# A change to a kernel

A Trainium2 kernel in raw Bass. Each change is traced through the code before it is run; then its result is given, and at the end why.

## The inputs

From the reference program:

~~~python
D_MODEL = 1024
BATCH = 1
SEQ = 256
DEPTH = 2
N_A_LAYERS = DEPTH // 2
N_B_LAYERS = DEPTH - N_A_LAYERS
A_HEADS = 8
A_HEAD_DIM = 128
A_WIDTH = A_HEADS * A_HEAD_DIM
A_CONV = 4
A_CHUNK = 64
B_HEADS = 16
B_GROUPS = 2
B_HPG = B_HEADS // B_GROUPS
B_HEAD_DIM = 64
B_WIDTH = B_HEADS * B_HEAD_DIM
N_BRANCH = 3
L_CMP = 32
CMP_STRIDE = 16
CMP_HIDDEN = 256
L_SLC = 64
N_SEL = 16
WINDOW = 512
Q_BLOCK = 64
NUM_BUCKETS = 32
MAX_DISTANCE = 128
EPS = 1e-6
NEG_INF = -1e30
SEL_BOOST = 1e9
CHUNK = 64
N_MIXERS = 2
N_SB_LAYERS = (DEPTH + 1) // 2
N_RG_LAYERS = DEPTH // 2
SB_HEADS = 16
SB_HEAD_DIM = D_MODEL // SB_HEADS
Q_BLOCK_2 = 128
RG_WIDTH = D_MODEL
RG_BLOCKS = 16
RG_BLOCK_DIM = RG_WIDTH // RG_BLOCKS
RG_CONV = 4
RG_C = 8.0
D_FF = 4 * D_MODEL
_drawn_inputs = setup_inputs
def setup_inputs(seed=0):
    out = dict(first_inputs(seed))
    for name, value in second_inputs(seed + 1).items():
        if name != "x":
            out[name + "_2"] = value
    return out
def setup_inputs(seed=0):
    import zlib
    import numpy as np
    out = dict(_drawn_inputs(seed))
    spreads = {}
    factors = {'rel_bias': 4.528,
     'ada_b': 2.994,
     'norm_g': 6.985,
     'a_onorm_g': 8.0,
     'kv_norm_g': 8.0,
     'cmp_pos_k': 8.0,
     'cmp_pos_v': 8.0,
     'cmp_k_w1': 4.197,
     'cmp_k_w2': 4.169,
     'norm_mix_2': 5.027,
     'norm_mlp_2': 3.659,
     'rg_conv_b_2': 5.342,
     'rg_b_a_2': 64.0,
     'rg_b_x_2': 49.05,
     'norm_final_2': 7.561}
    for name, (base, spread) in spreads.items():
        noise = np.random.default_rng([zlib.crc32(name.encode()), seed]).standard_normal(out[name].shape)
        drawn = base * np.exp(spread * noise) if base else spread * noise
        out[name] = __import__('jax').numpy.asarray(drawn.astype(out[name].dtype))
    for name, factor in factors.items():
        out[name] = (out[name] * factor).astype(out[name].dtype)
    return out
~~~

## The kernel

This version passes the check below. Parts that the changes do not touch are left out, as marked.

~~~python
from contextlib import ExitStack
import numpy as np
import concourse.bass as bass
from concourse import mybir
F32 = mybir.dt.float32
F32R = mybir.dt.float32r
BF16 = mybir.dt.bfloat16
ALU = mybir.AluOpType
ACT = mybir.ActivationFunctionType
AX = mybir.AxisListType.X
P = 128
T = 256
MT = T // P
D = 1024
KC = D // P
# ... lines 16 to 21 left out
CONV = 4
BH, BG, HD = 16, 2, 64
# ... lines 24 to 26 left out
NCMP = (T - L_CMP) // CMP_STRIDE + 1
# ... lines 28 to 91 left out
def weight_blocks(I):
    out = []
    def rows(name, w, cols, k0, nk, kind="mm"):
        src = w.rearrange("(c p) n -> p c n", p=P)[:, k0:k0 + nk, cols]
        out.append((kind, name, src, nk, src.shape[2]))
    def ada(layer, n, halves=(0, 1)):
        for half in halves:
            rows(f"ada{layer}", I["ada_w"][layer], slice(n * 512, (n + 1) * 512), 4 * half, 4, "ada")
    def token_major(name, w, cols):
        for half in range(2):
            rows(name, w, cols, 4 * half, 4)
    def out_half(name, w, half):
        for n in range(2):
            rows(name, w, slice(n * 512, (n + 1) * 512), 4 * half, 4)
# ... lines 106 to 121 left out
    for n in range(3):
        feature_major("kv", I["kv_w"], n * 256)
    b_in = I["b_in_w"][0]
# ... lines 125 to 127 left out
    for w in ("cmp_k_w1", "cmp_v_w1"):
        for half in range(2):
            rows(w, I[w], slice(0, CMP_HID), 8 * half, 8)
    for j, n in enumerate(Z_ORDER):
        token_major("b_z", b_in, slice(D + n * 512, D + (n + 1) * 512))
        if j < 4:
            ada(1, 4 + j // 2, halves=(j % 2,))
    for n in range(2):
        token_major("b_out", I["b_out_w"][0], slice(n * 512, (n + 1) * 512))
    qkv = I["sb_w_qkv_2"][0]
    for n in SB_FIRST:
        feature_major("sb_qk", qkv, n * 256)
    token_major("sb_v", qkv, slice(2 * D, 2 * D + 512))
    for n in SB_LATER[0:2]:
        feature_major("sb_qk2", qkv, n * 256)
    token_major("sb_v2", qkv, slice(2 * D + 512, 3 * D))
    for n in SB_LATER[2:4]:
        feature_major("sb_qk3", qkv, n * 256)
    for half in range(2):
        out_half("sb_o", I["sb_w_o_2"][0], half)
    def mlp(layer):
        up = I["mlp_w1_2"][layer]
        down = I["mlp_w2_2"][layer].rearrange("(c p) n -> p c n", p=P)
        for g in range(NFFG + 1):
            if g < NFFG:
                for n in range(2):
                    feature_major(f"up{layer}", up, g * FFG + n * 256)
            if g >= 1:
                for n in range(2):
                    c0 = (g - 1) * 4 + 2 * n
                    out.append(("mm", f"down{layer}", down[:, c0:c0 + 2, :], 2, D))
# ... lines 159 to 166 stand in the diff
class Chain:
    def __init__(self, eng, sem):
        self.eng, self.sem, self.n = eng, sem, 0
    def mark(self, ins):
        ins.then_inc(self.sem, 1)
        self.n += 1
    def settle(self):
        self.eng.wait_ge(self.sem, self.n)
    def link(self, ins):
        self.mark(ins)
        self.settle()
def build(nc, I, O):
    blocks = weight_blocks(I)
    mm_raw = [b for b, (kind, *_) in enumerate(blocks) if kind == "mm"]
    ada_raw = [b for b, (kind, *_) in enumerate(blocks) if kind == "ada"]
    mm_of = {b: m for m, b in enumerate(mm_raw)}
    ada_of = {b: a for a, b in enumerate(ada_raw)}
    first_mm, last_mm = {}, {}
# ... lines 185 to 187 left out
    with ExitStack() as ctx:
# ... lines 189 to 197 left out
        S = Semaphores()
        G = [ctx.enter_context(nc.psum_tensor(f"G{i}", [P, 512], F32)) for i in range(4)]
        TB = [ctx.enter_context(nc.psum_tensor(f"T{i}", [P, 512], F32)) for i in range(2)]
        X = [ctx.enter_context(nc.psum_tensor(f"X{i}", [P, 512], F32)) for i in range(2)]
# ... lines 202 to 206 left out
        hT_hi = sb("hT_hi", [P, KC, T], F32R)
        hT_lo = sb("hT_lo", [P, KC, T], F32R)
# ... lines 209 to 227 left out
        def param(name):
            at, n = PARAM[name]
            return params[:, at:at + n]
# ... lines 231 to 310 left out
        with ExitStack() as second:
# ... lines 312 to 314 left out
            uT_hi = [ssb(f"uT_hi{i}", [P, 4, T], F32R) for i in range(2)]
            uT_lo = [ssb(f"uT_lo{i}", [P, 4, T], F32R) for i in range(2)]
# ... lines 317 to 330 left out
            with ExitStack() as rg_stage:
# ... lines 332 to 334 left out
                gT = rsb("gT", [P, KC, T])
                xp2 = [rsb(f"xp2{i}", [P, 2, T + CONV - 1]) for i in range(2)]
                xc = rsb("xc", [P, KC, T])
# ... lines 338 to 340 left out
                den = rsb("den", [P, KC, T])
# ... lines 342 to 348 left out
        sq = [t.rearrange("p (h t) -> p h t", h=AH)
              for t in (osb[:, :, :].rearrange("p m d -> p (m d)"), ada_acc[:, 0:2 * D])]
        vT = xn[:, :, :].rearrange("p m d -> p (m d)").rearrange("p (h t) -> p h t", h=AH)
        block = ctx.enter_context(nc.Block())
        TR = {"h0": 0, "y0": 1, "kv": 2, "h1": 3, "y1": 4, "sb": 5, "m0": 6, "rg": 7, "m1": 8}
        XN = {"h0": 2, "y0": 4, "h1": 6, "y1": 8}
        XR = {r: 4 * r for r in range(1, 8)}
# ... lines 356 to 362 stand in the diff
        def sb_dst(f):
            n = (SB_FIRST + SB_LATER)[f]
            return (qS if n < 4 else kS)[:, 2 * (n % 4):2 * (n % 4) + 2, :], HD ** -0.5 if n < 4 else 1.0
        def o2_chunk(t, k):
            return t[k // 4][:, k % 4, :]
        def sz_of(j, t):
            n = Z_ORDER[j]
            return sz[:, t, n // 2, (n % 2) * 512:(n % 2 + 1) * 512]
        X_OF = {"kv": 1, "sb": 2, "m0": 4, "rg": 5, "m1": 6}
        X_BANK = {"kv": TB + G[0:2], "sb": TB + G[2:4], "m0": [X[0], G[0], G[1], TB[0]], "rg": TB + [G[0], G[2]], "m1": TB + G[0:2]}
        RSTD = {"kv": 3, "sb": 4, "sb2": 5, "m0": 6, "rg": 7, "m1": 8}
        gain_cols = {"kv": "kv_g", "m0": "mlp0", "rg": "mix1", "m1": "mlp1"}
        def gain(call, k):
            if call == "sb":
                return fg_mix[:, k:k + 1]
            return param(gain_cols[call])[:, k:k + 1]
        def slot_view(t, b):
            _, _, _, nk, n = blocks[b]
# ... lines 381 to 385 left out
        def branch_sum(eng, ch, j):
# ... lines 387 to 391 left out
            ch.settle()
            for q in range(MT):
                ch.mark(eng.tensor_tensor(xn[:, q, cs], sz[:, q, 1, cs], sz[:, q, 2, cs], ALU.add))
        def add_compressed(eng, q, cs):
            return eng.tensor_tensor(xn[:, q, cs], xn[:, q, cs], sz[:, q, 0, cs], ALU.add)
        @block.sync
        def _(sp):
            sp.dma_start(params[:, :], I["params"]).then_inc(S["params_in"], 16)
            for b, (kind, _, src, nk, n) in enumerate(blocks):
# ... lines 401 to 407 left out
                sp.dma_start(slot_view(raw[s], b), src).then_inc(S[f"raw_in{s}"], 16)
# ... lines 409 to 413 left out
        def _(pool):
            ch = Chain(pool, S["pool_own"])
            pool.dma_start(hot[:, :], I["hot"]).then_inc(S["hot_in"], 16)
            for i in range(3):
                pool.dma_start(rb32[i * BUCKETS:(i + 1) * BUCKETS, :], I["rel_bias"]).then_inc(S["rb_in"], 16)
            pool.dma_start(rbx[3 * BUCKETS:HOT_ROWS, :], I["neg_row"]).then_inc(S["hot_in"], 16)
            pool.wait_ge(S["ada_used"], 6)
            pool.dma_start(sb_mask[:, :], I["sb_mask"]).then_inc(S["mask_in"], 16)
            for i in range(2):
                pool.dma_start(gate_bc[i][:, :], I["ada_b"][i, 2 * D:3 * D].partition_broadcast(P)).then_inc(S["rows_in"], 16)
            pool.dma_start(final_bc[:, :], I["final_g"].partition_broadcast(P)).then_inc(S["rows_in"], 16)
            pool.dma_start(fg_col[:, :], I["final_g"].rearrange("(c p) -> p c", p=P),
                           allow_slow_non_contiguous=True).then_inc(S["rows_in"], 16)
            def ada_add(a):
# ... lines 428 to 434 left out
                acc = ada_acc[:, col:col + 512]
# ... lines 436 to 463 left out
            pool.dma_start(rep[:, :], I["rep"]).then_inc(S["cmp_in"], 16)
            for i, w in enumerate(("cmp_k_w2", "cmp_v_w2")):
                pool.dma_start(cw2[i][:, :, :], I[w].rearrange("(j p) d -> p j d", p=P)).then_inc(S["cmp_in"], 16)
# ... lines 467 to 481 left out
            pool.dma_start(nf_bc[:, :], I["norm_final_2"].partition_broadcast(P)).then_inc(S["nf_in"], 16)
# ... lines 483 to 485 left out
            for i, w in enumerate(("rg_w_a_2", "rg_w_x_2")):
                src = I[w][0].rearrange("(c two) i j -> two i c j", two=2)
                for half in range(2):
                    hp = slice(half * 64, half * 64 + 64)
                    pool.dma_start(wbd[i][hp, :, hp], src[half]).then_inc(S["wbd_in"], 16)
            for c in range(4):
                sl2 = slice(2 * c, 2 * c + 2)
                pool.wait_ge(S["rg_sig"], c + 1)
                nc.gpsimd.tensor_tensor(ii[:, sl2, :], ii[:, sl2, :], xc[:, sl2, :], ALU.mult).then_inc(S["rg_ix"], 1)
        @block.scalar
        def _(act):
            ch = Chain(act, S["act_own"])
            def split_hi(m):
# ... lines 499 to 502 left out
                if m >= SPLIT_SLOTS:
                    act.wait_ge(S["w_used"], m - SPLIT_SLOTS + 1)
                s = m % SPLIT_SLOTS
                nk, w = blocks[b][3:5]
                nc.scalar.activation(w_hi[s][:, 0:nk * w], raw[b % RAW_SLOTS][:, 0:nk * w], ACT.Copy).then_inc(S["w_hi"], 1)
            def log_exp_tables():
                act.preload_act_table_set("natural_log_exp_and_others")
            def square_sum(src, dst, total):
                ch.mark(nc.scalar.activation(dst, src, ACT.Square, accum_out=total))
            def root(dst, first_half, second_half, power=-0.5):
                ch.settle()
                ch.link(nc.scalar.activation(ss_half[:, :], first_half, ACT.Identity, scale=1.0 / D, bias=eps_col))
                for m in range(MT):
                    ch.mark(nc.scalar.activation(lnss[:, m:m + 1], second_half[:, m:m + 1], ACT.Ln, scale=1.0 / D,
                                                 bias=ss_half[:, m:m + 1]))
                ch.settle()
                return nc.scalar.activation(dst, lnss[:, :], ACT.Exp, scale=power)
            def norm_stats(r):
# ... lines 521 to 523 left out
                for i, (m, half) in enumerate([(0, 0), (0, 1), (1, 0), (1, 1)]):
# ... lines 525 to 528 left out
                    if half == 0:
                        ch.mark(nc.scalar.activation(ss_half[:, m:m + 1], ss[:, 0, m:m + 1], ACT.Identity, scale=1.0 / D,
                                                     bias=eps_col))
                    else:
                        ch.link(nc.scalar.activation(lnss[:, m:m + 1], ss[:, 1, m:m + 1], ACT.Ln, scale=1.0 / D,
                                                     bias=ss_half[:, m:m + 1]))
                        nc.scalar.activation(rstd[:, m:m + 1], lnss[:, m:m + 1], ACT.Exp, scale=-0.5).then_inc(S["rstd"], 1)
# ... lines 536 to 540 left out
            def x_hi(call, half):
                for g in (2 * half, 2 * half + 1):
                    act.wait_ge(S["tr_done"], 4 * TR[call] + g + 1)
                    for c in range(2):
                        k = 2 * g + c
                        ins = nc.scalar.activation(hT_hi[:, k, :], X_BANK[call][g][:, c * T:(c + 1) * T], ACT.Copy,
                                                   scale=gain(call, k))
                    ins.then_inc(S["hT_hi"], 1)
            def transposed_hi(call, scale=None, shifted=None, after=None):
# ... lines 550 to 553 left out
                for g in range(4):
# ... lines 555 to 559 left out
                    else:
                        for c in range(2):
                            k = 2 * g + c
                            src = bank[:, c * T:(c + 1) * T]
                            if shifted is None:
                                ins = nc.scalar.activation(hT_hi[:, k, :], src, ACT.Copy, scale=scale(k))
                            else:
                                ins = nc.scalar.activation(hT_hi[:, k, :], src, ACT.Identity,
                                                           scale=mod_scale[shifted][:, k:k + 1],
                                                           bias=mod_shift[shifted][:, k:k + 1])
# ... lines 570 to 634 left out
            nc.scalar.activation(lnn[:, :, :, :].rearrange("p a m h -> p (a m h)"), TB[0][:, 0:32], ACT.Ln,
                                 bias=eps_col).then_inc(S["lnn"], 1)
# ... lines 637 to 645 left out
                    act.wait_ge(S["tile0"], n + 1)
# ... lines 647 to 723 left out
            def split_for(m):
                split_hi(m + 2)
# ... lines 726 to 743 left out
            f0 = 12
            split_for(m0)
            act.wait_ge(S["kv_raw"], 1)
            for i in range(2):
                for g in range(BG):
                    src = tpair[0][g * HD:(g + 1) * HD, i, :]
# ... lines 750 to 754 left out
            for br in range(2):
                act.wait_ge(S["kv_raw"], 2 + br)
                bank = X[(f0 + 1 + br) % 2]
                for m in range(MT):
                    ins = nc.scalar.activation(vtok[br][:, m, :], bank[:, T + m * P:T + (m + 1) * P], ACT.Copy,
                                               scale=rstd[:, m:m + 1])
# ... lines 761 to 781 left out
            f0 = 15
# ... lines 783 to 794 left out
            for b in range(Z_TANH):
                if b == 1:
                    act.wait_ge(S["cmp_T"], 1)
                    for i in range(2):
                        nc.scalar.activation(hid[i][:, :, :], TB[i][:, 0:2 * BG * NCMP].rearrange("p (j n) -> p j n", j=2),
                                             ACT.Copy).then_inc(S["cmp_hid"], 1)
                if b == 2:
# ... lines 802 to 807 left out
                    nc.scalar.activation(vc[:, :, :], TB[1][0:NCMP, 0:BG * HD].rearrange("p (g d) -> p g d", g=BG),
                                         ACT.Copy).then_inc(S["cmp_v"], 1)
                m = first_mm["b_z"] + 2 * b
                split_for(m)
                act.wait_ge(S["w_used"], m + 2)
# ... lines 813 to 819 left out
            def head_exp(h):
                act.wait_ge(S["nmx"], h + 1)
                for br in range(2):
                    for q in range(MT):
                        i = 2 * br + q
                        sl_ = slice(0, P) if q == 0 else slice(P, 3 * P)
                        ins = nc.scalar.activation(pr[h % 2][:, br, sl_], pr[h % 2][:, br, sl_], ACT.Exp,
                                                   bias=nmx[:, h % 2, i:i + 1], accum_out=esum[:, h, br, q:q + 1])
# ... lines 828 to 830 left out
            def z_tanh(i):
                j, t = Z_TANH + i // 2, i % 2
                if t == 0:
                    act.wait_ge(S["tile0"], 4 + j + 1)
                else:
                    act.wait_ge(S["w_used"], first_mm["b_z"] + 2 * j + 2)
                nc.scalar.activation(sz_of(j, t), G[2 + t][:, :], ACT.Tanh, scale=0.5).then_inc(S["tanh"], 1)
# ... lines 838 to 844 left out
            for h in range(BH):
# ... lines 846 to 850 left out
                nc.scalar.activation(pT[h % 2][:, 0, :], TB[0][:, 0:384], ACT.Copy).then_inc(S["pT0"], 1)
# ... lines 852 to 858 left out
                if h == 12:
                    act.wait_ge(S["c_tr"], 1)
                    nc.scalar.activation(pcT, G[2][0:8 * NCMP, :], ACT.Copy).then_inc(S["c_trs"], 1)
# ... lines 862 to 867 left out
            for n in range(2):
                if n == 1:
                    split_for(m + 2)
                    act.wait_ge(S["w_used"], m + 3)
                    x_hi("sb", 0)
                    split_for(m + 3)
                    act.wait_ge(S["w_used"], m + 4)
# ... lines 875 to 886 left out
            nc.scalar.activation(r_row[:, :], TB[0][:, 0:T], ACT.Copy).then_inc(S["r_row_sb"], 1)
            for f in range(4):
                split_for(first_mm["sb_qk"] + f)
            def sb_values(b, t):
# ... lines 891 to 893 left out
                else:
                    act.wait_ge(S["w_used"], last_mm[stage] + 1)
                nc.scalar.activation(vS[:, t, b * 512:(b + 1) * 512], G[2 + t][:, :], ACT.Copy,
                                     scale=r_sb[:, t:t + 1]).then_inc(S["tm_out"], 1)
            def z_softplus(h):
                act.wait_ge(S["z_min"], h + 1)
                ch.link(nc.scalar.activation(es[h % 2][:, :, :], es[h % 2][:, :, :], ACT.Exp))
                nc.scalar.activation(es[h % 2][:, :, :], es[h % 2][:, :, :], ACT.Ln, bias=one_col).then_inc(S["z_ln"], 1)
            def z_hi(h):
# ... lines 903 to 905 left out
                nc.scalar.activation(es_hi[h % 2][:, :, :], es[h % 2][:, :, :], ACT.Copy).then_inc(S["z_hi"], 1)
# ... lines 907 to 939 left out
            def mlp_act(layer, f0):
                log_exp_tables()
                x_turn(f"m{layer}", ("sb_o", "rg_o")[layer])
                root(rstd_sq[:, :], ss[:, 0, :], ss[:, 1, :], power=-1.0).then_inc(S["rstd"], 1)
                mu = first_mm[f"up{layer}"]
                for g in range(NFFG + 1):
                    if g < NFFG:
                        m = mu if g == 0 else mu + 2 + 4 * (g - 1)
                        for n_ in range(2):
                            b = 2 * g + n_
                            act.wait_ge(S["w_used"], m + n_ + 1)
                            if b >= 2:
                                act.wait_ge(S["u_lo"], 2 * NFFG * layer + b - 1)
                            nc.scalar.activation(ur[b % 2][:, :, :], X[(f0 + b) % 2][:, :].rearrange("p (c t) -> p c t", c=2),
                                                 ACT.Relu).then_inc(S["fm_out"], 1)
                            split_for(m + n_)
                            act.wait_ge(S["fm_out"], f0 + b + 1)
                            if g >= 2 and n_ == 0:
                                act.wait_ge(S["w_used"], mu + 2 + 4 * (g - 1))
                            nc.scalar.activation(uT_hi[g % 2][:, 2 * n_:2 * n_ + 2, :], ur[b % 2][:, :, :],
# ... lines 960 to 966 left out
            log_exp_tables()
            half_stats("rg", 0)
            x_hi("rg", 0)
            split_for(last_mm["down0"])
            x_hi("rg", 1)
            half_stats("rg", 1)
            root(rstd[:, :], ss[:, 0, :], ss[:, 1, :]).then_inc(S["rstd"], 1)
            act.wait_ge(S["r_row"], 3)
            nc.scalar.activation(r_row[:, :], TB[0][:, 0:T], ACT.Copy).then_inc(S["r_row_sb"], 1)
            act.wait_ge(S["lam_min"], 1)
# ... lines 977 to 984 stand in the diff
                    for dst, bank, b in ((rr, G[c % 2], "rg_ba"), (ii, G[2 + c % 2], "rg_bx")):
                        ins = nc.scalar.activation(dst[:, k, :], bank[:, (k % 2) * T:(k % 2 + 1) * T], ACT.Sigmoid,
                                                   bias=param(b)[:, k:k + 1])
                        if (k, b) != (2 * c + 1, "rg_bx"):
                            ch.mark(ins)
                ins.then_inc(S["rg_sig"], 1)
                act.wait_ge(S["rg_sig"], c + 1)
                ch.settle()
                act.wait_ge(S["lam8"], 2)
                for k in (2 * c, 2 * c + 1):
                    ch.mark(nc.scalar.activation(th[:, k, :], rr[:, k, :], ACT.Tanh, scale=sl8[:, k:k + 1]))
            def rg_logs(c):
                sl2 = slice(2 * c, 2 * c + 2)
                ch.settle()
                nc.scalar.activation(den[:, sl2, :], th[:, sl2, :], ACT.Ln, bias=one_col).then_inc(S["rg_logs"], 1)
                act.wait_ge(S["rg_logs"], 2 * c + 1)
                nc.scalar.activation(th[:, sl2, :], th[:, sl2, :], ACT.Ln, scale=2.0, bias=const("tiny"))\
                    .then_inc(S["rg_logs"], 1)
                for k in (2 * c, 2 * c + 1):
                    ch.mark(nc.scalar.activation(rr[:, k, :], rr[:, k, :], ACT.Exp, scale=nsl8[:, k:k + 1]))
            def rg_root(c):
                sl2 = slice(2 * c, 2 * c + 2)
                act.wait_ge(S["rg_diff"], c + 1)
                ch.settle()
                nc.scalar.activation(th[:, sl2, :], th[:, sl2, :], ACT.Exp, scale=0.5).then_inc(S["rg_mult"], 1)
            for f in range(3):
                rg_block(f)
            rg_sigmoids(0)
            rg_block(3)
            rg_sigmoids(1)
            rg_block(4)
            rg_sigmoids(2)
# ... lines 1017 to 1037 stand in the diff
        def _(dve):
            ch = Chain(dve, S["dve_own"])
            a_next = [0]
            def split_lo(m):
                if m >= len(mm_raw):
                    return
                b = mm_raw[m]
                while a_next[0] < len(ada_raw) and ada_raw[a_next[0]] < b:
# ... lines 1046 to 1052 left out
                nc.vector.tensor_tensor(w_lo[s][:, 0:nk * w], raw[b % RAW_SLOTS][:, 0:nk * w],
                                        w_hi[s][:, 0:nk * w].bitcast(F32), ALU.subtract).then_inc(S["w_split"], 1)
            def ada_sum():
# ... lines 1056 to 1061 left out
                acc = ada_acc[:, col:col + 512]
                if a == 20:
                    dve.wait_ge(S["gate_rows"], 2)
                for c in range(4):
                    k = 4 * (a % 2) + c
                    if k == 0:
                        ins = nc.vector.tensor_scalar(acc, w[:, c, :], csil[:, k:k + 1], None, ALU.mult)
                    else:
                        if c == 0:
                            dve.wait_ge(S["ada_used"], a)
                        ins = nc.vector.scalar_tensor_tensor(acc, w[:, c, :], csil[:, k:k + 1], acc, ALU.mult, ALU.add)
# ... lines 1073 to 1080 left out
            def modulation(layer):
# ... lines 1082 to 1085 left out
                nc.vector.scalar_tensor_tensor(mod_scale[layer][:, :], mod_tmp[:, :], 1.0, param(f"norm_g{layer}"),
                                               ALU.add, ALU.mult).then_inc(S["mod"], 1)
                dve.wait_ge(S["mod"], layer + 1)
            def transposed_lo(call, scale=None):
                for g in range(4):
                    j = 4 * TR[call] + g
                    dve.wait_ge(S["hT_hi"], j + 1)
# ... lines 1093 to 1102 left out
                    ins.then_inc(S["hT_lo"], 1)
            def shifted_lo(call, layer):
                for g in range(4):
                    dve.wait_ge(S["hT_hi"], 4 * TR[call] + g + 1)
# ... lines 1107 to 1112 left out
                    nc.vector.tensor_tensor(hT_lo[:, 2 * g:2 * g + 2, :], tpair[g % 2][:, :, :],
                                            hT_hi[:, 2 * g:2 * g + 2, :].bitcast(F32), ALU.subtract)\
                        .then_inc(S["hT_lo"], 1)
            for i in range(2):
                nc.vector.memset(xpad[i][:, :, 0:CONV - 1], 0.0).then_inc(S["xpad_zero"], 1)
# ... lines 1118 to 1153 left out
            wconv = param("a_conv").rearrange("p (k c) -> p k c", k=CONV)
            def norm_factors():
# ... lines 1156 to 1158 left out
                nc.vector.scalar_tensor_tensor(cj[:, :, :], lnk, 0.5, gcs[:, 0:2, :], ALU.mult, ALU.add).then_inc(S["ge"], 1)
                ch.link(nc.vector.scalar_tensor_tensor(ge[:, :, :], lnk, -0.5, gcs[:, 0:2, :], ALU.mult, ALU.add))
                nc.vector.tensor_tensor(ge[:, :, :], ge[:, :, :], basp[:, :, 0:8], ALU.subtract).then_inc(S["ge"], 1)
                dve.wait_ge(S["ge"], 2)
                nc.vector.tensor_tensor(kdec[:, :], gcs[:, 2, :], cj[:, 0, :], ALU.subtract).then_inc(S["ge"], 1)
            for f in range(12):
# ... lines 1165 to 1168 left out
                dve.wait_ge(S["fm_out"], f + 1)
                if f >= 2:
                    dve.wait_ge(S["conv_silu"], f - 1)
                for k in range(CONV):
                    for c in range(2):
                        acc = cacc[f % 2][:, c, :]
                        src = xpad[f % 2][:, c, k:k + T]
# ... lines 1176 to 1200 left out
            def gate_row_0(i):
# ... lines 1202 to 1204 left out
                nc.vector.tensor_tensor(gate_bc[0][:, cs], X[1][:, :], gate_bc[0][:, cs], ALU.add).then_inc(S["gate_sb"], 1)
            def y0_lo(half):
                for g in (2 * half, 2 * half + 1):
                    dve.wait_ge(S["hT_hi"], 4 * TR["y0"] + g + 1)
                    nc.vector.scalar_tensor_tensor(hT_lo[:, 2 * g:2 * g + 2, :],
                                                   Y0_BANK[g][:, :].rearrange("p (c t) -> p c t", c=2), param("onorm"),
                                                   hT_hi[:, 2 * g:2 * g + 2, :].bitcast(F32), ALU.mult, ALU.subtract)\
                        .then_inc(S["hT_lo"], 1)
# ... lines 1213 to 1328 left out
            def split_for(m):
                split_lo(m + 2)
# ... lines 1331 to 1343 left out
                        dve.wait_ge(S["tile0"], pair + 1)
# ... lines 1345 to 1384 left out
            for i, w in enumerate(("pos_k", "pos_v")):
                for g in range(BG):
                    base = tok2[i][:, g, :]
                    for c in range(0, 16, 8):
                        src = base[:, 2 * c:2 * c + 16 * NCMP].rearrange("p (n x) -> p x n", x=16)[:, 0:16:2, :]
# ... lines 1390 to 1431 left out
            def gated_heads(h2):
                dve.wait_ge(S["o_head"], 2 * h2 + 2)
                for q in range(MT):
                    src = X[h2 % 2][:, :].rearrange("p (h b q d) -> p q b h d", h=2, b=2, q=MT)[:, q]
# ... lines 1436 to 1455 left out
            def c_scores():
                dve.wait_ge(S["c_score"], 2)
                for q in range(MT):
                    for odd in range(2):
                        src = G[2 + odd][:, q * 8 * NCMP:(q + 1) * 8 * NCMP].rearrange("p (h n) -> p h n", h=8)
# ... lines 1461 to 1489 left out
            def y1_lo(half):
                for g in (2 * half, 2 * half + 1):
                    dve.wait_ge(S["hT_hi"], 4 * TR["y1"] + g + 1)
                    nc.vector.tensor_tensor(hT_lo[:, 2 * g:2 * g + 2, :], Y1_BANK[g][:, :].rearrange("p (c t) -> p c t", c=2),
                                            hT_hi[:, 2 * g:2 * g + 2, :].bitcast(F32), ALU.subtract).then_inc(S["hT_lo"], 1)
# ... lines 1495 to 1557 left out
            def sb_read(f):
                if f < 4:
                    dve.wait_ge(S["w_used"], first_mm["sb_qk"] + f + 1)
                else:
                    dve.wait_ge(S["w_used"], first_mm[("sb_qk2", "sb_qk3")[f // 2 - 2]] + f % 2 + 1)
                bank = X[(19 + f) % 2] if f < 4 else G[2 + f % 2]
                dst, scale = sb_dst(f)
                nc.vector.scalar_tensor_tensor(dst, bank[:, :].rearrange("p (c t) -> p c t", c=2), scale,
                                               r_row[:, :].unsqueeze(1).to_broadcast([P, 2, T]),
                                               ALU.mult, ALU.mult).then_inc(S["fm_out"], 1)
# ... lines 1568 to 1580 left out
            def z_low(h):
                dve.wait_ge(S["z_hi"], h + 1)
                nc.vector.tensor_tensor(es_lo[h % 2][:, :, :], es[h % 2][:, :, :], es_hi[h % 2][:, :, :].bitcast(F32),
                                        ALU.subtract).then_inc(S["z_lo"], 1)
# ... lines 1585 to 1610 left out
            def mlp_dve(layer):
                f0 = 27 + 24 * layer
                mu = first_mm[f"up{layer}"]
                for g in range(NFFG + 1):
                    if g < NFFG:
                        m = mu if g == 0 else mu + 2 + 4 * (g - 1)
                        for n_ in range(2):
# ... lines 1618 to 1620 left out
                            dve.wait_ge(S["fm_out"], f0 + b + 1)
# ... lines 1622 to 1633 left out
                for i in range(4):
# ... lines 1635 to 1637 left out
                    else:
                        dve.wait_ge(S["w_used"], last_mm[f"down{layer}"] + 1)
                    cs = slice(n_ * 512, (n_ + 1) * 512)
                    nc.vector.scalar_tensor_tensor(xres[:, m, cs], G[2 * m + n_][:, :], rstd_sq[:, m:m + 1], xres[:, m, cs],
                                                   ALU.mult, ALU.add).then_inc(S["x_ready"], 1)
# ... lines 1643 to 1647 left out
            for i in range(2):
                nc.vector.memset(xp2[i][:, :, 0:CONV - 1], 0.0).then_inc(S["xp2_zero"], 1)
            ch.mark(nc.vector.tensor_scalar(nsl8[:, :], param("lam"), -1.0, None, ALU.mult))
            ch.settle()
# ... lines 1652 to 1657 left out
            dve.wait_ge(S["r_row_sb"], 3)
            wconv = param("rg_conv").rearrange("p (k c) -> p k c", k=CONV)
            f0 = 27 + 16
            def scaled(f):
                dve.wait_ge(S["w_used"], first_mm["rg_in"] + f + 1)
                dst = xp2[f % 2][:, :, CONV - 1:T + CONV - 1] if f < 4 else gT[:, 2 * (f - 4):2 * (f - 4) + 2, :]
                nc.vector.tensor_tensor(dst, X[(f0 + f) % 2][:, :].rearrange("p (c t) -> p c t", c=2),
# ... lines 1665 to 1680 stand in the diff
                        ch.settle()
                ins.then_inc(S["rg_conv"], 1)
            def rg_diff(c):
                sl2 = slice(2 * c, 2 * c + 2)
                dve.wait_ge(S["rg_logs"], 2 * c + 2)
                nc.vector.tensor_tensor(th[:, sl2, :], th[:, sl2, :], den[:, sl2, :], ALU.subtract).then_inc(S["rg_diff"], 1)
            def rg_scan(c):
                sl2 = slice(2 * c, 2 * c + 2)
                dve.wait_ge(S["rg_mult"], c + 1)
                dve.wait_ge(S["rg_ix"], c + 1)
                ch.link(nc.vector.tensor_tensor(ii[:, sl2, :], ii[:, sl2, :], th[:, sl2, :], ALU.mult))
                for k in (2 * c, 2 * c + 1):
                    ch.mark(nc.vector.tensor_tensor_scan(den[:, k, :], rr[:, k, :], ii[:, k, :], 0.0, ALU.mult, ALU.add))
# ... lines 1694 to 1723 stand in the diff
            for m in range(MT):
                dve.wait_ge(S["rstd"], RSTD["m1"] + m + 1)
                nc.vector.scalar_tensor_tensor(xn[:, m, :], xres[:, m, :], rstd[:, m:m + 1], nf_bc[:, :], ALU.mult, ALU.mult)\
                    .then_inc(S["out_ready"], 1)
        @block.tensor
        def _(pe):
            taken = [0]
# ... lines 1731 to 1733 left out
            def passes(out, lhs, rhs, first, last, shared=False):
                (lh, ll), (rh, rl) = lhs, rhs
                dt32(out, lh, rh, start=first, stop=False, skip_group_check=shared)
                dt32(out, lh, rl, start=False, stop=False, skip_group_check=shared)
                return dt32(out, ll, rh, start=False, stop=last, skip_group_check=shared)
            def take():
                m = taken[0]
                taken[0] += 1
                pe.wait_ge(S["w_split"], m + 1)
                s, b = m % SPLIT_SLOTS, mm_raw[m]
                return m, slot_view(w_hi[s], b), slot_view(w_lo[s], b)
            def hT(k, m=None):
# ... lines 1746 to 1754 stand in the diff
                for c in range(2):
                    if c == 1 and between is not None:
                        between()
                    for k in range(KC):
                        if c == 0:
                            fresh(call, k)
                        cs = slice(c * P, (c + 1) * P)
                        ins = passes(bank[:, c * T:(c + 1) * T], (hi[:, k, cs], lo[:, k, cs]), hT(k), k == 0, k == KC - 1)
                ins.then_inc(S["w_used"], 1)
            def x_transposes(call, half):
                for m in range(MT):
                    pe.wait_ge(S["x_ready"], XR[X_OF[call]] - 3 + 2 * half + m)
                    for g in (2 * half, 2 * half + 1):
                        for c in range(2):
                            k = 2 * g + c
                            ins = transpose(X_BANK[call][g][:, c * T + m * P:c * T + (m + 1) * P],
                                            xres[:, m, k * P:(k + 1) * P], ident)
                        if m == MT - 1:
                            ins.then_inc(S["tr_done"], 1)
            def turn_block(bank, call):
                _, hi, lo = take()
                for half in range(2):
                    if half == 1:
                        x_transposes(call, 1)
                    for c in range(2):
                        for k in range(4 * half, 4 * half + 4):
                            if c == 0:
                                fresh(call, k)
                            cs = slice(c * P, (c + 1) * P)
                            ins = passes(bank[:, c * T:(c + 1) * T], (hi[:, k, cs], lo[:, k, cs]), hT(k),
                                         (c, k) == (0, 0), (c, k) == (1, KC - 1), shared=True)
                ins.then_inc(S["w_used"], 1)
# ... lines 1787 to 1790 left out
            def token_blocks(banks, call=None, turn=None, between=None):
                for half in range(2):
                    if half == 1 and turn is not None:
                        x_transposes(turn, 0)
                    if half == 1 and between is not None:
                        between()
                    _, hi, lo = take()
                    for m in range(MT):
                        for c in range(4):
                            k = 4 * half + c
                            if m == 0:
                                fresh(call, k)
                            ins = passes(banks[m][:, :], hT(k, m), (hi[:, c, :], lo[:, c, :]), k == 0, k == KC - 1)
                        if (half, m) == (1, 0):
                            ins.then_inc(S["tile0"], 1)
                    ins.then_inc(S["w_used"], 1)
# ... lines 1807 to 1841 left out
            def few_columns(call, n):
                _, hi, lo = take()
# ... lines 1844 to 1846 left out
                ins.then_inc(S["w_used"], 1)
# ... lines 1848 to 1862 left out
            for f in range(12):
                if f >= 2:
                    pe.wait_ge(S["fm_out"], f - 1)
# ... lines 1866 to 1886 left out
            def z_piece(n, m, p):
# ... lines 1888 to 1890 left out
                hi, lo = z_split[2 * n + half]
# ... lines 1892 to 1894 left out
                if m == 0 and p == 3:
                    ins.then_inc(S["tile0"], 1)
                if m == 1 and p % 2 == 1:
                    ins.then_inc(S["w_used"], 1)
# ... lines 1899 to 1911 left out
            def out_first(n, m, pair):
                if m == 0 and pair == 0:
                    out_split.append(take()[1:])
                hi, lo = out_split[n]
# ... lines 1916 to 1918 left out
                if m == 1 and pair == 1:
                    ins.then_inc(S["w_used"], 1)
# ... lines 1921 to 2086 left out
            for n in range(2):
                _, hi, lo = take()
# ... lines 2089 to 2096 left out
                        ins.then_inc(S["tile0"], 1)
# ... lines 2098 to 2102 left out
            for br in range(2):
# ... lines 2104 to 2106 left out
                _, hi, lo = take()
# ... lines 2108 to 2126 left out
            for i in range(2):
                pe.wait_ge(S["win_lo"], i + 1)
                for half in range(2):
                    _, hi, lo = take()
# ... lines 2131 to 2183 left out
            def z_piece(p):
# ... lines 2185 to 2189 left out
                hi, lo = z_split[-1]
# ... lines 2191 to 2194 left out
                    ins.then_inc(S["tile0"], 1)
# ... lines 2196 to 2290 left out
            for f in range(2, 4):
                pe.wait_ge(S["fm_out"], 19 + f - 1)
                feature_block(X[(19 + f) % 2])
            def z_scores(h):
                if h >= 2:
                    pe.wait_ge(S["w_exp"], h - 1)
                if h % 4 == 0:
                    pe.wait_ge(S["fm_out"], 19 + h // 2 + 2)
# ... lines 2299 to 2330 left out
            _, hi, lo = take()
            for half in range(2):
                if half == 1:
                    first_head()
                    _, hi, lo = take()
# ... lines 2336 to 2341 left out
                ins.then_inc(S["w_used"], 1)
            later = []
            def sb_piece(i):
# ... lines 2345 to 2347 left out
                hi, lo = later[-1]
# ... lines 2349 to 2358 left out
                elif b in (2, 3):
                    m, pair = p // 2, p % 2
                    if b == 2 and pair == 0:
                        pe.wait_ge(S["fm_out"], 19 + 5 + m)
# ... lines 2363 to 2367 left out
                else:
# ... lines 2369 to 2371 left out
                    if (n, p) == (1, 0):
                        pe.wait_ge(S["fm_out"], 27)
                    ms = slice(m * P, (m + 1) * P)
# ... lines 2375 to 2377 left out
                if p == 3:
                    ins.then_inc(S["w_used"], 1)
# ... lines 2380 to 2393 left out
            for n in range(2):
                _, hi, lo = take()
                for m in range(MT):
                    if (n, m) == (1, 1):
                        x_transposes("m0", 0)
                    ms = slice(m * P, (m + 1) * P)
# ... lines 2400 to 2404 left out
                    if m == 0:
                        ins.then_inc(S["tile0"], 1)
                ins.then_inc(S["w_used"], 1)
            def mlp_pe(layer):
                f0 = 27 + 24 * layer
                for g in range(NFFG + 1):
                    if g < NFFG:
                        for n_ in range(2):
# ... lines 2413 to 2416 left out
                            if 2 * g + n_ >= 2:
                                pe.wait_ge(S["fm_out"], b - 1)
                            feature_block(X[b % 2])
                    if g >= 1:
                        q = g - 1
                        for n_ in range(2):
                            _, hi, lo = take()
                            pe.wait_ge(S["u_lo"], 2 * NFFG * layer + 2 * q + n_ + 1)
                            last = q == NFFG - 1 and n_ == 1
                            for i in range(4):
                                m, o = (i % 2, i // 2) if layer == 0 else (i // 2, i % 2)
                                ms = slice(m * P, (m + 1) * P)
                                for c in range(2):
                                    k = 2 * n_ + c
                                    ins = passes(G[2 * m + o][:, :], (uT_hi[q % 2][:, k, ms], uT_lo[q % 2][:, k, ms]),
                                                 (hi[:, c, o * 512:(o + 1) * 512], lo[:, c, o * 512:(o + 1) * 512]),
# ... lines 2433 to 2435 left out
                                if last and layer == 0 and i == 2:
                                    x_transposes("rg", 0)
                            ins.then_inc(S["w_used"], 1)
# ... lines 2439 to 2442 left out
            def rg_block(f):
# ... lines 2444 to 2447 left out
                if f >= 2:
                    pe.wait_ge(S["fm_out"], b - 1)
                feature_block(X[b % 2], between=rg_row if f == 1 else None)
            def rg_gates(c):
                pe.wait_ge(S["rg_conv"], c + 1)
                if c >= 2:
                    pe.wait_ge(S["rg_sig"], c - 1)
                for i in range(2):
                    for k in (2 * c, 2 * c + 1):
                        ins = dt32(G[2 * i + c % 2][:, (k % 2) * T:(k % 2 + 1) * T], wbd[i][:, k, :], xc[:, k, :],
# ... lines 2458 to 2460 left out
                rg_block(f)
            pe.wait_ge(S["wbd_in"], 64)
            rg_gates(0)
            rg_block(3)
            rg_gates(1)
            rg_block(4)
            rg_gates(2)
# ... lines 2468 to 2475 stand in the diff
           "rg_w_in_2", "rg_w_a_2", "rg_w_x_2", "rg_w_o_2", "norm_final_2"]
def host_arrays(inputs):
    a = {k: np.ascontiguousarray(inputs[k]) for k in _DIRECT}
    def cols(v):
        v = np.asarray(v)
        return v.reshape(-1, P).T
    ab = np.asarray(inputs["ada_b"])
    parts = {
# ... lines 2484 to 2493 left out
        "rg_conv": cols(inputs["rg_conv_w_2"][0]), "rg_conv_b": cols(inputs["rg_conv_b_2"]),
# ... lines 2495 to 2505 left out
    ins = {k: nc.dram_tensor(f"in_{k}", v.shape, mybir.dt.from_np(v.dtype), kind="ExternalInput").ap()
           for k, v in arrays.items()}
# ... lines 2508 to 2511 left out
~~~

## The check

Each version is built for the chip and then run in the instruction-level simulator with its race detector on. The run must end, and the outputs must be finite and agree with the reference within bounds. A version can fail by a data race, a semaphore race, a deadlock, NaN or inf, wrong values, a read of memory that it has not written, or a refusal by the build. The simulator fills memory that was never written with NaN and refuses most reads of bytes that still belong to an earlier tile. The race detector takes semaphore waits and drains, with what follows from them, as order. Queue order serves between TensorE's matmuls and transposes, except in the row-tile case below; on another engine it does not order a compute instruction's write after an earlier compute instruction's read, whatever the distance. It also counts as data races, when nothing orders them, two engines on one PSUM bank and 32-partition quadrant, reads included; two matmuls from different row tiles of one tiling mode into one bank and quadrant; and two Pool instructions in which different Q7 cores both read or both write the same 16 partitions, the cores being counted from each operand's start partition. A wait on an engine's compute instruction covers its earlier compute instructions. Most reads of SBUF or PSUM bytes last written under another tensor's name are refused, padding included.

## Change 1, to the kernel above

~~~diff
--- before.py
+++ after.py
@@ -159,8 +159,8 @@
     mlp(0)
     for n in (4, 5, 6, 7, 0, 1, 2, 3):
         feature_major("rg_in", I["rg_w_in_2"][0], n * 256)
-    for n in range(2):
-        token_major("rg_o", I["rg_w_o_2"][0], slice(n * 512, (n + 1) * 512))
+    for half in range(2):
+        out_half("rg_o", I["rg_w_o_2"][0], half)
     mlp(1)
     return out
 DELTA_ADA = range(8, 20)
@@ -356,7 +356,7 @@
         TR_BANK = TB + G[2:4]
         Y1_BANK = G[0:2] + TB
         Y0_BANK = [X[1], X[0]] + TB
-        HALVES_FIRST = ("a_out", "sb_o")
+        HALVES_FIRST = ("a_out", "sb_o", "rg_o")
         OUT_BANK = {"a_out": G, "b_out": G[2:4] + G[0:2], "sb_o": TB + G[2:4], "rg_o": G}
         Z_TILES = (3, 4, 7, 8)
         Z_SPLITS = (2, 4, 6, 8)
@@ -977,8 +977,17 @@
             ch.link(nc.scalar.activation(sl8[:, :], sl[:, :], ACT.Exp))
             nc.scalar.activation(sl8[:, :], sl8[:, :], ACT.Ln, bias=one_col).then_inc(S["lam_ln"], 1)
             f0 = 27 + 16
+            wconv = param("rg_conv").rearrange("p (k c) -> p k c", k=CONV)
             def rg_block(f):
                 split_for(first_mm["rg_in"] + f)
+                if f < 4:
+                    act.wait_ge(S["fm_out"], f0 + f + 1)
+                    for kc in (2 * f, 2 * f + 1):
+                        ins = nc.scalar.activation(xc[:, kc, :], xp2[f % 2][:, kc % 2, 0:T], ACT.Identity,
+                                                   scale=wconv[:, 0, kc:kc + 1], bias=param("rg_conv_b")[:, kc:kc + 1])
+                        if kc % 2 == 0:
+                            ch.mark(ins)
+                    ins.then_inc(S["rg_tap0"], 1)
             def rg_sigmoids(c):
                 act.wait_ge(S["rg_gates"], c + 1)
                 for k in (2 * c, 2 * c + 1):
@@ -1017,21 +1026,35 @@
             rg_sigmoids(3)
             log_exp_tables()
             rg_logs(0)
+            rg_logs(1)
             rg_block(5)
-            for c in range(1, 4):
-                rg_logs(c)
-                rg_root(c - 1)
-            rg_root(3)
-            split_for(first_mm["rg_in"] + 6)
-            for c in range(4):
+            rg_root(0)
+            rg_root(1)
+            def rg_gelu(c):
                 sl2 = slice(2 * c, 2 * c + 2)
                 act.wait_ge(S["fm_out"], f0 + 5 + c)
                 nc.scalar.activation(gT[:, sl2, :], gT[:, sl2, :], ACT.Gelu_apprx_tanh).then_inc(S["rg_gelu"], 1)
-            for c in range(4):
+            def rg_hi(c):
                 sl2 = slice(2 * c, 2 * c + 2)
                 act.wait_ge(S["rg_y"], c + 1)
-                nc.scalar.activation(hT_hi[:, sl2, :], xc[:, sl2, :], ACT.Copy).then_inc(S["rg_hi"], 1)
+                nc.scalar.activation(uT_hi[c // 2][:, 2 * (c % 2):2 * (c % 2) + 2, :], xc[:, sl2, :], ACT.Copy)\
+                    .then_inc(S["rg_hi"], 1)
+            for c in range(2):
+                rg_gelu(c)
+            split_for(first_mm["rg_in"] + 6)
+            for c in range(2):
+                rg_hi(c)
+            log_exp_tables()
+            for c in range(2, 4):
+                rg_logs(c)
             split_for(first_mm["rg_in"] + 7)
+            for c in range(2, 4):
+                rg_root(c)
+            for c in range(2, 4):
+                rg_gelu(c)
+            for c in range(2, 4):
+                rg_hi(c)
+            split_for(first_mm["rg_o"])
             mlp_act(1, 27 + 16 + 8)
             norm_stats(7)
         @block.vector
@@ -1665,16 +1688,13 @@
                                         r_row[:, :].unsqueeze(1).to_broadcast([P, 2, T]), ALU.mult).then_inc(S["fm_out"], 1)
             def conv(f):
                 dve.wait_ge(S["fm_out"], f0 + f + 1)
-                for k in range(CONV):
+                dve.wait_ge(S["rg_tap0"], f + 1)
+                for k in range(1, CONV):
                     for c in range(2):
                         kc = 2 * f + c
                         acc = xc[:, kc, :]
                         src = xp2[f % 2][:, c, k:k + T]
-                        if k == 0:
-                            ins = nc.vector.tensor_scalar(acc, src, wconv[:, k, kc:kc + 1], param("rg_conv_b")[:, kc:kc + 1],
-                                                          ALU.mult, ALU.add)
-                        else:
-                            ins = nc.vector.scalar_tensor_tensor(acc, src, wconv[:, k, kc:kc + 1], acc, ALU.mult, ALU.add)
+                        ins = nc.vector.scalar_tensor_tensor(acc, src, wconv[:, k, kc:kc + 1], acc, ALU.mult, ALU.add)
                         if (k, c) != (CONV - 1, 1):
                             ch.mark(ins)
                     if k < CONV - 1:
@@ -1694,30 +1714,42 @@
             def rg_lo(c):
                 sl2 = slice(2 * c, 2 * c + 2)
                 dve.wait_ge(S["rg_hi"], c + 1)
-                nc.vector.tensor_tensor(hT_lo[:, sl2, :], xc[:, sl2, :], hT_hi[:, sl2, :].bitcast(F32), ALU.subtract)\
-                    .then_inc(S["rg_lo"], 1)
-            for f in range(6):
+                cs2 = slice(2 * (c % 2), 2 * (c % 2) + 2)
+                nc.vector.tensor_tensor(uT_lo[c // 2][:, cs2, :], xc[:, sl2, :], uT_hi[c // 2][:, cs2, :].bitcast(F32),
+                                        ALU.subtract).then_inc(S["rg_lo"], 1)
+            def rg_out(c):
+                sl2 = slice(2 * c, 2 * c + 2)
+                dve.wait_ge(S["rg_gelu"], c + 1)
+                ch.settle()
+                nc.vector.tensor_tensor(xc[:, sl2, :], den[:, sl2, :], gT[:, sl2, :], ALU.mult).then_inc(S["rg_y"], 1)
+            for f in range(5):
                 scaled(f)
                 split_for(first_mm["rg_in"] + f)
                 if f < 4:
                     conv(f)
             rg_diff(0)
-            for c in range(1, 4):
+            scaled(5)
+            rg_diff(1)
+            split_for(first_mm["rg_in"] + 5)
+            for c in range(2):
+                rg_scan(c)
+            scaled(6)
+            for c in range(2):
+                rg_out(c)
+            split_for(first_mm["rg_in"] + 6)
+            for c in range(2):
+                rg_lo(c)
+            for c in range(2, 4):
                 rg_diff(c)
-                rg_scan(c - 1)
-            rg_scan(3)
-            scaled(6)
-            split_for(first_mm["rg_in"] + 6)
             scaled(7)
-            for c in range(4):
-                sl2 = slice(2 * c, 2 * c + 2)
-                dve.wait_ge(S["rg_gelu"], c + 1)
-                ch.settle()
-                nc.vector.tensor_tensor(xc[:, sl2, :], den[:, sl2, :], gT[:, sl2, :], ALU.mult).then_inc(S["rg_y"], 1)
-                if c >= 1:
-                    rg_lo(c - 1)
-            rg_lo(3)
             split_for(first_mm["rg_in"] + 7)
+            for c in range(2, 4):
+                rg_scan(c)
+            for c in range(2, 4):
+                rg_out(c)
+            for c in range(2, 4):
+                rg_lo(c)
+            split_for(first_mm["rg_o"])
             project("rg_o", 14, "m1")
             mlp_dve(1)
             dve.wait_ge(S["nf_in"], 16)
@@ -1746,9 +1778,7 @@
                 sl = slice(0, T) if m is None else slice(m * P, (m + 1) * P)
                 return hT_hi[:, k, sl], hT_lo[:, k, sl]
             def fresh(call, k):
-                if call == "rg_y" and k % 2 == 0:
-                    pe.wait_ge(S["rg_lo"], k // 2 + 1)
-                elif call is not None and k % 2 == 0:
+                if call is not None and k % 2 == 0:
                     pe.wait_ge(S["hT_lo"], 4 * TR[call] + k // 2 + 1)
             def feature_block(bank, call=None, between=None):
                 _, hi, lo = take()
@@ -2468,8 +2498,22 @@
             rg_gates(3)
             for f in range(5, 8):
                 rg_block(f)
-            token_blocks(G[0:2], "rg_y")
-            token_blocks(G[2:4], turn="m1")
+            for half in range(2):
+                for n in range(2):
+                    _, hi, lo = take()
+                    for m in range(MT):
+                        if (half, n, m) == (1, 1, 1):
+                            x_transposes("m1", 0)
+                        for c in range(4):
+                            k = 4 * half + c
+                            if (n, m) == (0, 0) and k % 2 == 0:
+                                pe.wait_ge(S["rg_lo"], k // 2 + 1)
+                            ms = slice(m * P, (m + 1) * P)
+                            ins = passes(G[2 * n + m][:, :], (uT_hi[half][:, c, ms], uT_lo[half][:, c, ms]),
+                                         (hi[:, c, :], lo[:, c, :]), k == 0, k == KC - 1)
+                        if half == 1 and m == 0:
+                            ins.then_inc(S["tile0"], 1)
+                    ins.then_inc(S["w_used"], 1)
             mlp_pe(1)
 _DIRECT = ["x", "rel_bias", "ada_w", "ada_b", "a_in_w", "a_out_w", "kv_w", "cmp_k_w1", "cmp_k_w2", "cmp_v_w1",
            "cmp_v_w2", "b_in_w", "b_out_w", "final_g", "mlp_w1_2", "mlp_w2_2", "sb_w_qkv_2", "sb_w_o_2",
~~~

### Trace

1. The diff in order.
 - `weight_blocks`: the four `rg_o` blocks go from column-major order (n, half) to (half, n); each still has 4 chunks of 512 columns.
 - `HALVES_FIRST` gains `rg_o`; its `OUT_BANK` stays G.
 - ACT: tap 0 of the convolution moves here, reading `xp2`, writing `xc`, incrementing the new `rg_tap0`. Logs, roots, gelus and hi splits become two groups of two chunks. `rg_hi` writes `uT_hi` instead of `hT_hi`. `split_for(first_mm["rg_o"])` is new.
 - DVE: `conv` starts at k=1. `rg_lo` writes `uT_lo`. `rg_out` is a helper, and the sequence is regrouped.
 - PE: the `rg_y` branch of `fresh` goes. An explicit half/n/m loop reads `uT` into G[2n+m], with `x_transposes("m1", 0)` at (1,1,1).

2. Weight order against consumption. The raw blocks come as (half 0, n 0), (0,1), (1,0), (1,1). The PE loop takes in that order and uses `hi[:, c, :]` with k = 4*half+c, so weight rows and activation chunks agree. G[0..3] hold four groups in four different banks, k==0 starting and k==7 stopping each. No `first_mm` meets another open group: the Trainium skill's PSUM page puts the zero region at one bank. This matches.

3. Tap 0, operands. `activation(xc[:, kc, :], xp2[f % 2][:, kc % 2, 0:T], ACT.Identity, scale=wconv[:, 0, kc:kc+1], bias=...)` takes two [P,1] fp32 pointers, which ACT allows. f=0 gives kc 0,1 and f=3 gives kc 6,7. Is column 0..2 of `xp2` written before ACT reads? The memsets are DVE instructions ahead of `scaled(0)`, and ACT waits `fm_out` ≥ f0+f+1, which `scaled(f)` raises; a wait covers earlier DVE work. The same wait orders the first write of `xc` after anything DVE had already seen. Closed by `act.wait_ge(S["fm_out"], f0 + f + 1)`.

4. Can `scaled(2)` overwrite xp2[0] under the ACT read? `conv(0)` on DVE waits `rg_tap0` ≥ 1, raised by the kc=1 instruction, which covers kc=0; `scaled(2)` comes later on DVE. DVE's own conv(0) reads: conv(1) marks its k=1 pair and settles, so those reads are complete before `scaled(2)`. conv's k=1 read of `acc` follows the `rg_tap0` wait. The f=3 case is the same, with `rg_tap0` 4.

5. Does ACT waiting for `scaled(f)` hang? PE block f needs split first+f, made by `split_for(first+f-2)` on both engines. At f=3, ACT has finished `rg_sigmoids(0)`, which needs `rg_gates(0)`; that needs `conv(0)`, `rg_tap0` 1, already given. PE then runs block 3, DVE scales, ACT taps. PE block f's `fm_out` wait asks only for scaled(f-2). No cycle.

6. The middle section, ACT: logs 0, logs 1, split first+7, root 0, root 1, gelu 0, gelu 1, split first+8, hi 0, hi 1. DVE: diff 0, scaled 5, diff 1, split first+7, scan 0, scan 1, scaled 6, out 0, out 1, split first+8, lo 0, lo 1. `rg_logs` reaches 2 then 4, and diff waits 2 and 4. Root 0 and 1 wait `rg_diff` 1 and 2, both issued before any scan. Gelu 0 waits f0+5 (scaled 4), gelu 1 f0+6 (scaled 5). scaled 6 waits PE block 6, which needs fm_out f0+5 and split first+6 from `split_for(4)`. out 0 waits `rg_gelu` 1. Hi 0 waits `rg_y` 1. Each wait points to an earlier item.

7. The last section. ACT: logs 2,3 (`rg_logs` to 8), split first+9, root 2,3, gelu 2,3, hi 2,3, split first+10. DVE: diff 2,3 (waits 6, 8), scaled 7, split first+9, scan 2,3, out 2,3, lo 2,3, split first+10. scaled 7 needs PE block 7: fm_out f0+6 from scaled 5, split first+7 from step 6. Gelu 3 waits f0+8 from scaled 7. The slot wait of ACT's split first+9 asks for at most block 7 even with two slots, and block 7 depends on nothing later. SPLIT_SLOTS itself is not printed. No hang.

8. In-place hazards. scan(0) writes `den` after diff(0) read it: the `ch.link` in `rg_scan` waits on a later DVE instruction. `rr` Exp on ACT precedes root on ACT, so `rg_mult` covers it. out writes `xc`, last read by Pool (covered by `rg_ix`) and by the gate matmuls (covered through `rg_sig`, which Pool waited for). `ch.settle()` in `rg_out` covers the scans' marks. Ordered.

9. `uT` reuse. Do writes to `uT_hi[0]` race with PE's `down0` reads? scaled(4) waited for PE's `w_used` past those blocks, and ACT's gelu waited on scaled(4). DVE's old reads of `uT_hi` precede too. Index: c=1 goes to `uT_hi[0]` 2:4, c=2 to `uT_hi[1]` 0:2; PE reads `uT_hi[half][:, c]`, waiting `rg_lo` 1,2 at k=0,2 and 3,4 at k=4,6. Same names are written and read. For n=1 and m=1, earlier waits hold. uT lies in `second`, outside `rg_stage`.

10. Reuse afterwards. `mlp_act(1)` writes `uT_hi[0]` only after `act.wait_ge(S["w_used"], m + n_ + 1)` on the first up block, later in PE order than every rg_o matmul, and PE matmuls complete in program order. DVE's `uT_lo` write follows through `fm_out`. `hT` for `m1` is rewritten after `tr_done` of transposes that follow all rg_in blocks. Closed.

11. Banks and residual. G was read by `rg_sigmoids(3)`, before `rg_hi(0)` on ACT, and PE waits `rg_lo` 1 first. X_BANK m1 half 0 is TB, whose `r_row` read DVE waited for. `x_transposes("m1",0)` waits `x_ready` 21 and 22; these need tiles (n 0, m 0) and (n 0, m 1), complete with block (1,0), which PE finished before (1,1,1). `tile0` rises twice, as before. The layout equals that of the printed `sb_o` second half, which has the transposes at (1,1).

12. Splits of rg_o: 0 and 1 come from rg_in+6 and +7, 2 from the new call. rg_o 3 and later lie with `project` and `x_turn`, whose bodies are left out; whether their halves-first path starts at first+1 cannot be read. `S["rg_tap0"]` rests on the unprinted `Semaphores` class. Nothing printed contradicts either.

13. Weighing. No printed line yields a fault. The riskiest new access is ACT's read of `xp2` with its write of `xc`; it is closed by the `fm_out` wait before and DVE's `rg_tap0` wait after. The remaining doubt is the hidden split sequence, where a missing split would show as a deadlock. The forecast is a pass.

Verdict before the run: it passes the check (chance of passing: 77 in 100).

### Result

The version passed the check. It also gave the right result on a Trainium2 chip.

## Why change 1 passed

A near version failed with a data race:

~~~text
RaceCondition: Single-core race (core 0)
WRITE(sb_hT_hi) without proper synchronization with prior op READ(sb_hT_hi) which is PE instruction #5166, but this WRITE is only synchronized with PE instructions through #5139.
Prior Instruction I-9719 :  PE Matmult out=[dt.float32@X0_set+256:[[512, 128], [1, 256]]] in=[dt.float32r@sb_hT_hi_set:[[2048, 128], [1, 256]], dt.float32r@sb_w_lo0_set+128:[[2048, 128], [1, 128]]] start_tensor_calc=False stop_tensor_calc=False tile_size=(128, 128) tile_position=(0, 0) 
[cut]
~~~

From that version to this one:

~~~diff
--- before.py
+++ after.py
@@ -1038,5 +1038,6 @@
                 sl2 = slice(2 * c, 2 * c + 2)
                 act.wait_ge(S["rg_y"], c + 1)
-                nc.scalar.activation(hT_hi[:, sl2, :], xc[:, sl2, :], ACT.Copy).then_inc(S["rg_hi"], 1)
+                nc.scalar.activation(uT_hi[c // 2][:, 2 * (c % 2):2 * (c % 2) + 2, :], xc[:, sl2, :], ACT.Copy)\
+                    .then_inc(S["rg_hi"], 1)
             for c in range(2):
                 rg_gelu(c)
@@ -1714,6 +1715,7 @@
                 sl2 = slice(2 * c, 2 * c + 2)
                 dve.wait_ge(S["rg_hi"], c + 1)
-                nc.vector.tensor_tensor(hT_lo[:, sl2, :], xc[:, sl2, :], hT_hi[:, sl2, :].bitcast(F32), ALU.subtract)\
-                    .then_inc(S["rg_lo"], 1)
+                cs2 = slice(2 * (c % 2), 2 * (c % 2) + 2)
+                nc.vector.tensor_tensor(uT_lo[c // 2][:, cs2, :], xc[:, sl2, :], uT_hi[c // 2][:, cs2, :].bitcast(F32),
+                                        ALU.subtract).then_inc(S["rg_lo"], 1)
             def rg_out(c):
                 sl2 = slice(2 * c, 2 * c + 2)
@@ -1777,7 +1779,5 @@
                 return hT_hi[:, k, sl], hT_lo[:, k, sl]
             def fresh(call, k):
-                if call == "rg_y" and k % 2 == 0:
-                    pe.wait_ge(S["rg_lo"], k // 2 + 1)
-                elif call is not None and k % 2 == 0:
+                if call is not None and k % 2 == 0:
                     pe.wait_ge(S["hT_lo"], 4 * TR[call] + k // 2 + 1)
             def feature_block(bank, call=None, between=None):
@@ -2507,7 +2507,9 @@
                         for c in range(4):
                             k = 4 * half + c
-                            if (n, m) == (0, 0):
-                                fresh("rg_y", k)
-                            ins = passes(G[2 * n + m][:, :], hT(k, m), (hi[:, c, :], lo[:, c, :]), k == 0, k == KC - 1)
+                            if (n, m) == (0, 0) and k % 2 == 0:
+                                pe.wait_ge(S["rg_lo"], k // 2 + 1)
+                            ms = slice(m * P, (m + 1) * P)
+                            ins = passes(G[2 * n + m][:, :], (uT_hi[half][:, c, ms], uT_lo[half][:, c, ms]),
+                                         (hi[:, c, :], lo[:, c, :]), k == 0, k == KC - 1)
                         if half == 1 and m == 0:
                             ins.then_inc(S["tile0"], 1)
~~~

The place to break was the destination of the early `rg_hi` and `rg_lo` of chunks 0 and 1. The regrouping puts them after `scaled(6)` but before `scaled(7)`. `scaled(6)` waits `first_mm["rg_in"] + f + 1`, so only PE block 6 is known finished, while block 7 may still read every chunk of `hT`.

The near version wrote `hT_hi` there. Its message fits: with f0 = 43, block 7 uses `X[(43+7) % 2]` = X0. The read at X0+256 with `w_lo0` offset 128 is c=1, k=0, third pass. That is the block's 24+3 = 27th matmul, and 5166−27 = 5139, consistent with the last matmul of block 6. The writer is cut, but the only line of the diff above that writes `hT_hi` is ACT's `rg_hi`. The same overlap on `hT_lo` was not run separately.

The original kernel also wrote `hT_hi`, but every `rg_y` came after `scaled(7)` on DVE, which waited for block 7.

Here the split goes to `uT_hi[c // 2]` and `uT_lo[c // 2]`. Block 7 does not read these, and their old `down0` reads are ordered through `scaled(4)` and `fm_out`. The rule comes from the check: a write needs a wait covering the earlier read on another engine.

The trace in hindsight. Step 9 decided it: the old `down0` readers of `uT` are behind `scaled(4)`, and the new reader waits `rg_lo`. The trace never asked why `hT` was abandoned, nor noted that the early `rg_hi` overlaps block 7; it named the `xp2` tap as riskiest instead, which is sound but is not what the near version broke. Step 7 left SPLIT_SLOTS open, and step 12 rested on left-out bodies (`project`, `x_turn`, `Semaphores`); the pass settles these for the simulator, and the chip gave the right result.

To carry over. When a change moves writes earlier across a reordered section, find which consumer's wait used to cover the destination's last reader, and check that the new position still follows it or that the new buffer has no such reader.
